# A change to a kernel

A Trainium2 kernel in raw Bass. Each change is traced through the code before it is run; then its result is given, and at the end why.

## The inputs

From the reference program:

~~~python
D_MODEL = 1024
BATCH = 1
SEQ = 256
DEPTH = 2
DEC_BATCH = 8
DEC_SEQ = 1
PAST_LEN = 256
PAGE_SIZE = 128
F32 = jnp.float32
EPS = 1e-6
POOL_WIDTH = D_MODEL // 4
POOL_GROUPS = 4
POOL_GROUP_WIDTH = POOL_WIDTH // POOL_GROUPS
POOL_WINDOWS = (2, 4, 8, 16)
POOL_PREV = max(POOL_WINDOWS) - 1
DIFF_HEADS = 4
DIFF_HEAD_DIM = D_MODEL // 16
DIFF_V_DIM = 2 * DIFF_HEAD_DIM
QK_WIDTH = DIFF_HEADS * 2 * DIFF_HEAD_DIM
ATTN_WIDTH = DIFF_HEADS * DIFF_V_DIM
Q_BLOCK = 128
SSM_WIDTH = D_MODEL // 4
SSM_GROUP_CH = 16
SSM_GROUPS = SSM_WIDTH // SSM_GROUP_CH
SSM_STATE = 64
DT_MIN = 0.001
DT_MAX = 0.1
IN_WIDTH = POOL_WIDTH + 2 * QK_WIDTH + ATTN_WIDTH + SSM_WIDTH
MIX_WIDTH = POOL_WIDTH + ATTN_WIDTH + SSM_WIDTH
NUM_BUCKETS = 32
MAX_EXACT = NUM_BUCKETS // 2
MAX_DISTANCE = 128
N_EXPERTS = 64
TOP_K = 8
N_EXPERT_GROUPS = 8
TOPK_GROUPS = 4
D_EXPERT = D_MODEL // 4
D_SHARED = D_EXPERT
ROUTED_SCALE = 2.5
kernel_name = 'hybrid_pool_diffattn_s5_moe_step'
~~~

The reference program's inputs, by name, type and shape:

~~~text
x_prompt: float32 [1, 256, 1024]
x_sample: float32 [8, 1, 1024]
cache_k: float32 [21, 2, 128, 4, 128]
cache_v: float32 [21, 2, 128, 4, 128]
state_pool: float32 [8, 2, 15, 256]
state_ssm_re: float32 [8, 2, 16, 64]
state_ssm_im: float32 [8, 2, 16, 64]
page_table: int32 [8, 2]
c_prompt: float32 [1, 1024]
c_sample: float32 [8, 1024]
rel_bias: float32 [32, 4]
w_ada: float32 [2, 1024, 6144]
b_ada: float32 [2, 6144]
norm1_g: float32 [2, 1024]
norm2_g: float32 [2, 1024]
final_g: float32 [1024]
w_in: float32 [2, 1024, 2048]
w_out: float32 [2, 1024, 1024]
pool_w: float32 [2, 4, 64, 64]
pool_scale: float32 [2, 256]
lam_q1: float32 [2, 64]
lam_k1: float32 [2, 64]
lam_q2: float32 [2, 64]
lam_k2: float32 [2, 64]
subln_g: float32 [2, 128]
ssm_a_re: float32 [2, 16, 64]
ssm_a_im: float32 [2, 16, 64]
ssm_log_dt: float32 [2, 16]
ssm_b_re: float32 [2, 16, 64, 16]
ssm_b_im: float32 [2, 16, 64, 16]
ssm_c_re: float32 [2, 16, 16, 64]
ssm_c_im: float32 [2, 16, 16, 64]
ssm_d: float32 [2, 256]
glu_w: float32 [2, 256, 256]
glu_b: float32 [2, 256]
router_w: float32 [2, 1024, 64]
router_bias: float32 [2, 64]
exp_w_gate: float32 [2, 64, 1024, 256]
exp_w_up: float32 [2, 64, 1024, 256]
exp_w_down: float32 [2, 64, 256, 1024]
shared_w_gate: float32 [2, 1024, 256]
shared_w_up: float32 [2, 1024, 256]
shared_w_down: float32 [2, 256, 1024]
~~~

## The kernel

This version passes the check below. Parts that the changes do not touch are left out, as marked.

~~~python
import math
import numpy as np
import concourse.bass as bass
from concourse import mybir
F32 = mybir.dt.float32
I32 = mybir.dt.int32
U32 = mybir.dt.uint32
ACT = mybir.ActivationFunctionType
ALU = mybir.AluOpType
AX = mybir.AxisListType
P = 128
D = 1024
KD = D // P
DEPTH = 2
NP_ = 256
NS = 8
T = NP_ + NS
# ... lines 18 to 24 left out
PROJ = IN_W // P
ORDER = [C_U, C_U + 1, *range(C_U)]
SG, SN, SCH = 16, 64, 16
SC = SG * SN // P
PAST, PAGE = 256, 128
PAGES = PAST // PAGE
ROWS = NS * HEADS * 2
NE, TOPK, NG, TOPG = 64, 8, 8, 4
PG = NE // NG
assert TOPK == 8 and PG == 8
SCALE_R = 2.5
SEG = 2048
ADA_SEGS, IN_SEGS, OUT_SEGS = 6 * D // 256, IN_W // 256, D // 256
WIDE_ADA, WIDE_IN = ADA_SEGS // 2, IN_SEGS // 2
ADA_FIRST = 4
ADA_IN = {ADA_FIRST: 5, ADA_FIRST + 1: 8, ADA_FIRST + 2: 11}
ADA_ATTN = ADA_FIRST + len(ADA_IN)
ADA_RING = ADA_ATTN + 1
ADA_LOAD = {ADA_FIRST: 1, ADA_FIRST + 1: 2, ADA_FIRST + 2: 3, ADA_FIRST + 3: 4}
# ... lines 44 to 46 left out
NARROW_OUT = 2 * (ADA_RING - ADA_FIRST)
NARROW_SHARED = NARROW_OUT + OUT_SEGS - 1
NARROW_FILLS = NARROW_SHARED + 1
assert WIDE_FILLS % 2 == 0 and NARROW_FILLS % 2 == 0
B = 64
# ... lines 52 to 65 stand in the diff
SPARE_STEPS = [n for n in range(NSTEP) if STEPS[n] >= NE]
MAIN_DOWN = [[n for n in range(r, NSTEP, NDOWN) if STEPS[n] < NE] for r in range(NDOWN)]
TOP = 16384
PAD = 4096
assert BLOCKS * B < TOP and T * TOPK < PAD
NEG = -1e30
ROUND = 12582912.0
# ... lines 73 to 78 left out
K_INV = K_ID + P
K_T = K_INV + 2 * NP_
K_HALF = K_T + NP_
# ... lines 82 to 91 left out
K_SPARE = K_FIRST + NE
K_DST = K_SPARE + NE
K_ROW = K_DST + 3 * TOPK
K_Y = K_ROW + DEPTH
K_SUM = K_Y + 1
K_END = K_SUM + 32
def shape_constants():
    c = np.zeros((P, K_END), np.float32)
    c[:, K_ID:K_ID + P] = np.eye(P)
    t = np.arange(NP_)
    for half in range(4):
        rows = slice(64 * (half % 2), 64 * (half % 2) + 64)
        cols = slice(K_INV + NP_ * (half // 2), K_INV + NP_ * (half // 2) + NP_)
        c[rows, cols] = 1.0 / np.minimum(WINDOWS[half], t + 1)
    c[:, K_T:K_T + NP_] = t
    for h in range(2):
        c[64 * h:64 * h + 64, K_HALF + h] = 1.0
    low = np.arange(NG)[None, :] < np.arange(NG)[:, None]
    c[:, K_LOW:K_LOW + NG * NG] = low.reshape(-1)
    row = np.arange(ROWS)
# ... lines 112 to 115 left out
    n = np.arange(PAST + 1)
    large = 16 + (np.log(np.maximum(n, 1).astype(np.float32) / 16) / math.log(8.0) * 16).astype(np.int32)
    bucket = np.where(n < 16, n, np.minimum(large, 31))
# ... lines 119 to 122 left out
        c[:, K_LAM + 2 * l + 1] = 1.0 - init
    c[:, K_ONE:K_ONE + P] = 1.0
    i = np.arange(P)
    c[:, K_BEFORE:K_BEFORE + P] = i[:, None] < i[None, :]
    e = np.arange(NE)
# ... lines 128 to 134 stand in the diff
    for q in range(4):
        c[32 * q + np.arange(32), K_SUM + np.arange(32)] = 1.0
    return c
class Signal:
    def __init__(self, sem, per_layer, first=0):
        self.sem, self.per_layer, self.first = sem, per_layer, first
    def by(self, layer, k):
        return layer * self.per_layer + self.first + k
    def parts(self):
        return [Signal(self.sem, self.per_layer, n) for n in range(self.per_layer)]
class Links:
    def __init__(self, eng, sem):
        self.eng, self.sem, self.made = eng, sem, 0
    def __call__(self, ins):
        self.wait(self.mark(ins))
    def mark(self, ins):
        self.made += 1
        ins.then_inc(self.sem, 1)
        return self.made
    def wait(self, link):
        self.eng.wait_ge(self.sem, link)
def program(nc, a, out):
# ... lines 157 to 164 left out
    def placed(name, of, first, shape, dt):
        return nc.alloc_sbuf_tensor_at(name, shape, dt, offset=places[of] + 4 * first)
# ... lines 167 to 170 left out
    cst = sb("cst", [P, K_END])
    xT = sb("xT", [P, KD, T])
    hT = sb("hT", [P, KD, T])
    projT = sb("projT", [P, PROJ, T])
    mixT = sb("mixT", [P, KD, T])
    wide = sb("wide", [P, 2, 2, SEG])
    narrow = sb("narrow", [P, 2, SEG])
    vbuf = sb("vbuf", [P, 4, PAGES, 512])
    kbuf = sb("kbuf", [P, 2, PAGES, 512])
    sinT = sb("sinT", [P, SC, NP_])
    cosT = sb("cosT", [P, SC, NP_])
    oT = sb("oT", [P, HEADS, T])
    rowsP = sb("rowsP", [P, 4, 512])
# ... lines 184 to 194 left out
    bbT = sb("bbT", [P, 2, 2, P])
# ... lines 196 to 231 left out
    hrows = nc.dram_tensor("hrows", (T, D), F32, kind="Internal").ap()
    yrows_k = nc.dram_tensor("yrows_k", (T * TOPK, D), F32, kind="Internal").ap()
    sgate = nc.dram_tensor("sgate", (NS, TOPK), F32, kind="Internal").ap()
    ident = cst[:, K_ID:K_ID + P]
    ones = cst[:, K_ONE:K_ONE + P]
    half = cst[:, K_HALF:K_HALF + 2]
    kspare = hT[:, :, :].rearrange("p k t -> p (k t)")[:, 0:2 * PAGES * 512].rearrange("p (j g n) -> p j g n", j=2, g=PAGES)
    kpages = [kbuf[:, 0], kbuf[:, 1], kspare[:, 0], kspare[:, 1]]
    vpages = [vbuf[:, 0], vbuf[:, 1], vbuf[:, 2], vbuf[:, 3], *kpages]
    xrows = projT[:, :, :].rearrange("p a b -> p (a b)")[:, 0:4 * D].rearrange("p (a b) -> p a b", a=4)
    skews = scratch[:, 0:HEADS * BUCKET_COLS].rearrange("p (h i) -> p h i", h=HEADS)
    modrow = scratch[:, 0:1024].rearrange("p (a b) -> p a b", a=2)
    modrow_late = placed("modrow_late", "cosT", 0, [P, 4, 512], F32)
# ... lines 245 to 250 left out
    vflat = vbuf[:, :, :, :].rearrange("p a g n -> p (a g n)")
# ... lines 252 to 262 left out
    pe64 = mixT[0:ROWS, 2:5, :].rearrange("p k t -> p (k t)")[:, 0:PAST + 1]
    comb = mixT[0:ROWS, 2:5, :].rearrange("p k t -> p (k t)")[:, 2 * T:2 * T + NS * HEADS]
    selb = oT[0:NS, :, :].rearrange("p a b -> p (a b)")[:, 0:NS * P].rearrange("p (b q) -> p b q", b=NS)
    relbs = placed("relbs", "mixT", HEADS * P, [32, NS, HEADS, 2], F32)
    relbw = mixT[0:32, :, :].rearrange("p a b -> p (a b)")[:, 0:HEADS * P].rearrange("p (h q) -> p h q", h=HEADS)
    span = 2 * (PREV + NP_)
    ue, win_a, win_b = (vflat[:, 2048 + n * span:2048 + (n + 1) * span].rearrange("p (c t) -> p c t", c=2) for n in range(3))
    pooled = mixT[:, 0:2, :]
    act_sh = scratch[:, 0:2 * T].rearrange("p (f t) -> p f t", f=2)
    scT = scratch[0:NE, 2 * T:3 * T]
    PICK = 3 * T
    pick_b = scratch[:, PICK:PICK + 3 * TOPK * BLOCKS].rearrange("p (t k b) -> p t k b", t=3, k=TOPK)
    ROW = PICK + 3 * TOPK * BLOCKS
    pick_a = [scratch[:, ROW:ROW + TOPK * B].rearrange("p (k r) -> p k r", k=TOPK),
              *(placed(f"pick_a{n}", "oT", TOPK * B * n, [P, TOPK, B], F32) for n in range(2))]
# ... lines 278 to 283 stand in the diff
    silu, act, actT = (scratch[:, PICK + 256 * n:PICK + 256 * n + 256].rearrange("p (n f) -> p n f", n=2) for n in range(3))
    raw_at = [("vbuf", 0), ("kbuf", 0), ("wide", 0), ("projT", 0), ("wide", 2 * SEG)]
    raw = [placed(f"raw{n}", of, first, [P, 2, SEG], F32) for n, (of, first) in enumerate(raw_at)]
    down_at = [("narrow", 0), ("mixT", 0), ("narrow", SEG), ("hT", 0)]
    dn = [placed(f"dn{n}", of, first, [P, 2, D], F32) for n, (of, first) in enumerate(down_at)]
    xg = [placed(f"xg{n}", "cosT", 512 * n, [P, 512], F32) if n < 4 else
          placed(f"xg{n}", "scratch", PICK + 768 + 512 * (n - 4), [P, 512], F32) if n < 6 else
          placed(f"xg{n}", "rowsS", (TOPK + 3) * NE + 512 * (n - 6), [P, 512], F32) for n in range(NX)]
    xTs = [placed(f"xTs{n}", "oT", 512 * n, [P, KD, 2, 32], F32) for n in range(2)]
    ytok = [placed(f"ytok{n}", "rowsP", 512 * n, [P, 512], F32) for n in range(NY)]
    htok = placed("htok", "projT", 0, [P, 3, D], F32)
    idx_x = placed("idx_x", "decS", 0, [P, BLOCKS], U32)
    idx_y = placed("idx_y", "stS", 0, [P, BLOCKS], U32)
    idx_w = placed("idx_w", "prodm", 0, [P, SPARE], U32)
    gk = placed("gk", "prodm", SPARE, [P, 3, TOPK], F32)
    gsel = placed("gsel", "qk", 0, [NS * TOPK, NS], F32)
# ... lines 300 to 308 stand in the diff
    beyond = cflat[:, 192:384].rearrange("p (t e) -> p t e", t=3)
    spares = cflat[:, 384:448]
# ... lines 311 to 316 stand in the diff
    pairs2 = cflat[:, 1376:1568].rearrange("p (t g e) -> p t g e", t=3, g=NG)
    g8 = cflat[:, 1568:1760].rearrange("p (t g e) -> p t g e", t=3, g=NG)
    start_loaded = sem("start_loaded")
    pages_loaded = sem("pages_loaded")
# ... lines 321 to 334 left out
    rows_copied, mag_in, crow_ready, lam_sums = sig("params_vector", 4).parts()
# ... lines 336 to 339 left out
    dt_ready, mag_ready, lam_exp = sig("params_scalar", 3).parts()
    angle_ready = sig("angle_ready", 1 + SC // 2)
    sines_ready = sig("sines_ready", 1 + SC // 2)
    ada_loaded = [sig(f"ada_loaded{q}", 32) for q in range(ADA_FIRST)]
    x_part = sig("x_part", KD)
    ada_made = sig("ada_made", 12)
    ada_copied = sig("ada_copied", 12)
    ada_turned = sig("ada_turned", 12)
    ada_late = sig("ada_late", WIDE_ADA - ADA_FIRST)
# ... lines 349 to 360 left out
    dec_turned, dec_weights, dec_o_turned, sam_made = sig("dec_tensor", 4).parts()
    dec_exp, dec_o_copied = sig("dec_scalar", 2).parts()
# ... lines 363 to 375 left out
    chosen_ready, sh_act, rows_ready, spare_ready, sh_added, gk_ready, gsel_ready, sam_added = \
        sig("route_vector", 8).parts()
# ... lines 378 to 387 left out
    gelu_ready, glu_gate = sig("ssm_scalar", 2).parts()
    pool_sample, st_ready, y_ready, ssm_mixed, dec_scored, dec_max, comb_ready, w32_ready, o_ready, o_root = \
        sig("mixer_vector", 10).parts()
    st_turned, glu_made = sig("ssm_tensor", 2).parts()
# ... lines 392 to 411 left out
    down_loaded = [sig(f"down_loaded{r}", 16 * len(MAIN_DOWN[r])) for r in range(NDOWN)]
    spare_raw = [sig(f"spare_raw{r}", 32 * SPARE // 2) for r in range(2)]
    spare_down = [sig(f"spare_down{r}", 16 * SPARE // 2) for r in range(2)]
    x_gathered = [sig(f"x_gathered{r}", 16 * NSTEP // NX) for r in range(NX)]
    y_scattered = [sig(f"y_scattered{r}", 16 * NSTEP // NY) for r in range(NY)]
    x_turned = sig("x_turned", NSTEP)
    gu_made = sig("gu_made", NSTEP)
    silu_ready = sig("silu_ready", NSTEP)
    act_ready = sig("act_ready", NSTEP)
    act_turned = sig("act_turned", NSTEP)
    actT_ready = sig("actT_ready", NSTEP)
    down_made = sig("down_made", NSTEP)
    y_copied = sig("y_copied", NSTEP)
    y_loaded = [[sig(f"y_loaded{g}_{t}", 16) for t in range(2)] for g in range(4)]
    ysam_loaded = sig("ysam_loaded", 16)
    y_summed = sig("y_summed", 2)
# ... lines 428 to 434 left out
    vlink, alink, plink = sem("vector_link"), sem("scalar_link"), sem("pool_link")
# ... lines 436 to 441 left out
    def down_at_step(layer, n):
        if STEPS[n] >= NE:
            o = SPARE_STEPS.index(n)
            return spare_down[o % 2].sem, spare_down[o % 2].by(layer, 16 * (o // 2 + 1))
        return down_loaded[n % NDOWN].sem, down_loaded[n % NDOWN].by(layer, 16 * (MAIN_DOWN[n % NDOWN].index(n) + 1))
    def gathered_at(layer, n):
        return x_gathered[n % NX].sem, x_gathered[n % NX].by(layer, 16 * (n // NX + 1))
    def scattered_at(layer, n):
# ... lines 450 to 456 stand in the diff
        return rowsP[:, 2 + q % 2, :] if q in ADA_IN else modrow_late[:, q % 4, :]
    def wide_at(layer, f):
        return wide_loaded[f % 2], 32 * (layer * (WIDE_FILLS // 2) + f // 2 + 1)
    def narrow_at(layer, f):
        return narrow_loaded[f % 2], 16 * (layer * (NARROW_FILLS // 2) + f // 2 + 1)
    def first_parameters(eng, layer, part=None):
        n0 = [0]
        def par(dst, src):
            n0[0] += 1
            if part is None or n0[0] - 1 in part:
# ... lines 467 to 479 left out
        assert n0[0] == N_FIRST, n0
    def mid_parameters(eng, layer, part=None):
        n0 = [0]
        def par(dst, src):
            n0[0] += 1
            if part is None or n0[0] - 1 in part:
# ... lines 486 to 494 left out
        assert n0[0] == N_MID, n0
    def late_parameters(eng, layer, part=None):
        n0 = [0]
        def par(dst, src):
            n0[0] += 1
            if part is None or n0[0] - 1 in part:
# ... lines 501 to 512 left out
        assert n0[0] == N_LATE, n0
    @block.sync
    def _(sp):
# ... lines 516 to 519 left out
        def half_block(t):
            return t.rearrange("p (k n) -> p k n", k=KD // 2)
        def block_columns(w, s, j):
            return w[:, 512 * s:512 * s + 512].rearrange("(k p) n -> p k n", p=P)[:, 4 * j:4 * j + 4]
        def load(sem_, dst, src):
# ... lines 525 to 531 stand in the diff
                sp.wait_ge(ada_made.sem, ada_made.by(layer, f - 2 - WIDE_IN + ADA_RING + 1))
        def wide_fill(layer, f):
            ada, win = a["w_ada"][layer], a["w_in"][layer]
            wait_wide(layer, f)
            for j in range(2):
                if f == 0:
                    sp.dma_start(seg(wide[:, 0, j]), columns(win, ORDER[2 * j] // 2)).then_inc(wide_loaded[0], 16)
                elif f < WIDE_IN:
                    first = ORDER[4 * f] * P
                    assert ORDER[4 * f:4 * f + 4] == list(range(ORDER[4 * f], ORDER[4 * f] + 4))
# ... lines 542 to 546 left out
        def early_ada(layer, q):
            for j in range(2):
                sp.dma_start(half_block(early_at(layer, q)[:, j]), block_columns(a["w_ada"][layer], q, j)).then_inc(ada_loaded[q].sem, 16)
        def narrow_ada(layer, q):
            if q > ADA_FIRST:
                sp.wait_ge(ada_made.sem, ada_made.by(layer, q))
            elif layer == 0:
                sp.wait_ge(ada_made.sem, ada_made.by(layer, 3))
            else:
                sp.wait_ge(x_ready.sem, x_ready.by(layer, 1))
            for j in range(2):
                sp.dma_start(half_block(narrow[:, j]), block_columns(a["w_ada"][layer], q, j)).then_inc(narrow_loaded[j], 16)
        load(start_loaded, cst[:, :], a["consts"])
# ... lines 560 to 566 left out
        for q in range(ADA_FIRST):
            early_ada(0, q)
        for layer in range(DEPTH):
            wout = a["w_out"][layer]
            for f in range(WIDE_OUT):
# ... lines 572 to 575 left out
                for q in range(ADA_FIRST, ADA_RING):
# ... lines 577 to 582 left out
            for f in range(OUT_SEGS - 1):
                if f < 2:
                    sp.wait_ge(ada_made.sem, ada_made.by(layer, ADA_RING))
                else:
                    sp.wait_ge(out_made.sem, out_made.by(layer, 2 * f))
                sp.dma_start(seg(narrow[:, f % 2]), columns(wout, f + 1)).then_inc(narrow_loaded[f % 2], 16)
# ... lines 589 to 591 left out
            def gate_up(n):
# ... lines 593 to 595 left out
                elif n == 1:
                    sp.wait_ge(ada_late.sem, ada_late.by(layer, WIDE_ADA - ADA_FIRST))
# ... lines 598 to 604 left out
                else:
                    sp.wait_ge(gu_made.sem, gu_made.by(layer, n - NRAW + 1))
                for j, name in enumerate(("exp_w_gate", "exp_w_up")):
                    sp.dma_start(raw[n % NRAW][:, j], a[name][layer, b].rearrange("(p k) n -> p (k n)", p=P))\
                        .then_inc(raw_loaded[n % NRAW].sem, 16)
            def down(n):
# ... lines 611 to 619 left out
                else:
                    sp.wait_ge(down_made.sem, down_made.by(layer, n - NDOWN + 1))
                sp.dma_start(dn[n % NDOWN][:, :, :].rearrange("p j n -> p (j n)"),
                             a["exp_w_down"][layer, b].rearrange("(p j) n -> p (j n)", p=P))\
                    .then_inc(down_loaded[n % NDOWN].sem, 16)
            for n in range(NSTEP + 2):
                if n < NSTEP and STEPS[n] < NE:
                    gate_up(n)
                if n == 1:
                    sp.wait_ge(out_made.sem, out_made.by(layer, 2 * (OUT_SEGS - 1)))
                    sp.dma_start(narrow[:, 1].rearrange("p (k n) -> p k n", k=2),
# ... lines 631 to 633 left out
                if n == PARAMS_STEP and layer + 1 < DEPTH:
                    sp.wait_ge(params_free, layer + 1)
                    sp.wait_ge(cache_stored, layer + 2)
                if n >= PARAMS_STEP and layer + 1 < DEPTH:
                    two = range(2 * (n - PARAMS_STEP), 2 * (n - PARAMS_STEP) + 2)
# ... lines 639 to 658 stand in the diff
            dst, n = (out["y_prompt"][0, P * t:P * t + P, :], P) if t < 2 else (out["y_sample"][:, 0, :], NS)
            sp.dma_start(dst, yrows[0:n, t, :]).then_inc(y_stored, 16)
        sp.wait_ge(y_stored, 48)
    @block.gpsimd
    def _(pool):
# ... lines 664 to 666 left out
        chain = Links(pool, plink)
# ... lines 668 to 673 left out
        gp.memset(placed("rowsS_all", "rowsS", 0, [P, 14 * P], F32)[:, :], 0.0)
# ... lines 675 to 688 left out
        for layer in range(DEPTH):
# ... lines 690 to 696 left out
            pool.wait_ge(ada_made.sem, ada_made.by(layer, ADA_FIRST))
# ... lines 698 to 701 left out
            chain(gp.tensor_copy(ue[:, :, PREV:], projT[:, C_POOL:C_POOL + 2, 0:NP_]))
            inv = cst[:, K_INV:K_INV + 2 * NP_].rearrange("p (c t) -> p c t", c=2)
# ... lines 704 to 712 left out
            gp.tensor_tensor(pooled[:, :, 0:NP_], pooled[:, :, 0:NP_], ue[:, :, PREV:], ALU.subtract)\
# ... lines 714 to 732 left out
            for n, name in enumerate(("k_prompt", "v_prompt")):
                o = out[name].rearrange("b l s h d -> b l s (h d)")
                for t in range(2):
                    store(o[0, layer, P * t:P * t + P, :], rowsP[:, 2 * n + t, :])
# ... lines 737 to 763 left out
            def scatter(n):
                b = STEPS[n]
                pool.wait_ge(y_copied.sem, y_copied.by(layer, n + 1))
                pool.indirect_dma_start(yrows_k.rearrange("t (h d) -> (t h) d", h=2),
                                        bass.IndirectOffsetOnAxis(ap=idx_y[:, b:b + 1], axis=0), ytok[n % NY][:, :], None,
                                        bounds_check=2 * T * TOPK - 1, oob_is_err=False).then_inc(y_scattered[n % NY].sem, 16)
# ... lines 770 to 788 left out
            for n in range(NSTEP):
# ... lines 790 to 793 left out
                if m < NSTEP and STEPS[m] >= NE:
                    pool.wait_ge(gu_made.sem, gu_made.by(layer, n + 1))
                    for j, name in enumerate(("exp_w_gate", "exp_w_up")):
                        spare_weights(name, raw[m % NRAW][:, j], m, spare_raw)
                if n == 8:
                    pool.wait_ge(gk_ready.sem, gk_ready.by(layer, 1))
                    load(sgate_moved.sem, sgate, gk[0:NS, 2, :])
# ... lines 801 to 811 left out
    def _(pe):
# ... lines 813 to 834 left out
        mm(ps[0:ROWS, 2, 0:PAST + 1], relbs[:, :, :, :].rearrange("p a b c -> p (a b c)"),
           cst[0:32, K_BKT:K_BKT + PAST + 1], start=True, stop=True).then_inc(start_ready, 1)
# ... lines 837 to 839 left out
        def sum_square(bank, parts, layer, k, done):
            pe.wait_ge(parts.sem, parts.by(layer, k + 1))
# ... lines 842 to 847 left out
        def ada(layer, q, bank):
# ... lines 849 to 851 left out
            elif q < ADA_RING:
                for j in range(2):
                    pe.wait_ge(*narrow_at(layer, 2 * (q - ADA_FIRST) + j))
# ... lines 855 to 864 left out
            ins.then_inc(ada_made.sem, 1)
# ... lines 866 to 899 left out
        for layer in range(DEPTH):
            def W(s, k=1):
                pe.wait_ge(s.sem, s.by(layer, k))
# ... lines 903 to 1235 left out
            def gate_up(n):
# ... lines 1237 to 1243 left out
                ins.then_inc(gu_made.sem, 1)
            def down(n):
# ... lines 1246 to 1256 left out
                ins.then_inc(down_made.sem, 1)
# ... lines 1258 to 1287 left out
            for c in range(KD):
                turn(ps[:, c, P:2 * P], ysum[1][:, P * c:P * c + P], P).then_inc(moe_turned.sem, 1)
# ... lines 1290 to 1301 left out
    def _(se):
        act_ = nc.scalar.activation
        chain = Links(se, alink)
# ... lines 1305 to 1312 left out
        def square(parts, done, layer):
            for k in range(KD):
                se.wait_ge(parts.sem, parts.by(layer, k + 1))
                act_(hT[:, k, :], xT[:, k, :], ACT.Square).then_inc(done.sem, 1)
        def ada_copy(layer, q, bank):
            se.wait_ge(ada_made.sem, ada_made.by(layer, q + 1))
# ... lines 1319 to 1340 left out
        def root(bank):
            act_(rstd[:, :], ps[:, bank, 0:T], ACT.Sqrt, bias=epsilon, scale=1.0 / D).then_inc(sd_ready.sem, 1)
        def shift(layer, first, c0):
            for k in range(KD):
                se.wait_ge(h_scaled.sem, h_scaled.by(layer, first + k + 1))
                act_(hT[:, k, 0:NP_], hT[:, k, 0:NP_], ACT.Identity, bias=modT[:, c0 + k, 0:1]).then_inc(h_ready.sem, 1)
        def sines(layer, p):
# ... lines 1348 to 1351 left out
            act_(cosT[:, 2 * p:2 * p + 2, :], a1, ACT.Sin, bias=quarter, scale=-1.0).then_inc(sines_ready.sem, 1)
# ... lines 1353 to 1363 left out
        for layer in range(DEPTH):
            def W(s, k=1):
                se.wait_ge(s.sem, s.by(layer, k))
# ... lines 1367 to 1381 left out
            for i, c in enumerate(ORDER):
                W(proj_made, i + 1)
                act_(projT[:, c, :], ps[:, i % 2, 0:T], ACT.Copy).then_inc(proj_copied.sem, 1)
# ... lines 1385 to 1393 left out
                if i == 1:
                    W(b_turned)
                    act_(bbT[:, :, :, :].rearrange("p a b c -> p (a b c)"), ps[:, 7, :], ACT.Copy).then_inc(cb_copied.sem, 1)
# ... lines 1397 to 1400 left out
                elif i in (9, 10):
                    n = i - 9
                    W(pool_made, n + 1)
                    act_(mixT[:, n, :], ps[:, 7, 0:T], ACT.Copy, scale=pT[:, R_PS + n:R_PS + n + 1]).then_inc(pool_mixed.sem, 1)
# ... lines 1405 to 1482 left out
            for k in range(KD):
                W(out_added, k + 1)
                act_(hT[:, k, :], xT[:, k, :], ACT.Square).then_inc(squares_2.sem, 1)
# ... lines 1486 to 1529 left out
    def _(dve):
        v = nc.vector
        ts, tt, stt, cp = v.tensor_scalar, v.tensor_tensor, v.scalar_tensor_tensor, v.tensor_copy
        chain = Links(dve, vlink)
# ... lines 1534 to 1554 left out
        def norm_scale(A, B, done):
            if B is None:
                for k in range(KD):
                    stt(hT[:, k, :], xT[:, k, :], A[:, k:k + 1], rstd[:, :], ALU.mult, ALU.mult).then_inc(done, 1)
# ... lines 1559 to 1563 left out
            for k in range(KD):
                stt(hT[:, k, 0:NP_], xT[:, k, 0:NP_], A[:, k, 0:1], rstd[:, 0:NP_], ALU.mult, ALU.mult).then_inc(done, 1)
        S = lambda n: sp_[:, n, :]
# ... lines 1567 to 1587 left out
        def prepare_angle(layer):
# ... lines 1589 to 1597 left out
            ts(S(4), S(4), -3.1415925, 3.1415925, ALU.max, ALU.min).then_inc(angle_ready.sem, 1)
# ... lines 1599 to 1644 left out
        def modulate(layer):
            dve.wait_ge(ada_turned.sem, ada_turned.by(layer, ADA_FIRST))
            tt(modT[:, 0:16, :], ps[:, 2, 0:16 * NC].rearrange("p (a b) -> p a b", b=NC),
               pT[:, R_BADA:R_BADA + 16].unsqueeze(2).to_broadcast([P, 16, NC]), ALU.add).then_inc(mod_ready.sem, 1)
# ... lines 1649 to 1651 left out
        def angles(layer, p):
# ... lines 1653 to 1667 left out
            ts(a0, a0, -3.1415925, 3.1415925, ALU.max, ALU.min).then_inc(angle_ready.sem, 1)
# ... lines 1669 to 1675 left out
        for layer in range(DEPTH):
            def W(s, k=1):
                dve.wait_ge(s.sem, s.by(layer, k))
# ... lines 1679 to 1730 left out
            def pool_samples():
# ... lines 1732 to 1743 left out
                tt(pooled[:, :, NP_:T], pooled[:, :, NP_:T], projT[:, 0:2, NP_:T], ALU.subtract).then_inc(pool_sample.sem, 1)
# ... lines 1745 to 1761 left out
            def biased_scores(n):
# ... lines 1763 to 1772 left out
                v.tensor_reduce(sm[:, 12 + 2 * (n % 2):14 + 2 * (n % 2)], s, AX.X, ALU.min).then_inc(negmax.sem, 1)
# ... lines 1774 to 1789 left out
            for b in range(NS):
# ... lines 1791 to 1801 left out
                if b == 3:
                    W(glu_gate)
                    tt(mixT[:, 6:8, :], zv, gv, ALU.mult).then_inc(ssm_mixed.sem, 1)
# ... lines 1805 to 1807 left out
            ts(sm[0:ROWS, 9:10], sm[0:ROWS, 8:9], -1.0, None, ALU.mult).then_inc(dec_max.sem, 1)
# ... lines 1809 to 1832 left out
            tt(modT[:, 16:40, :], modT[:, 16:40, :],
               pT[:, R_BADA + 16:R_BADA + 40].unsqueeze(2).to_broadcast([P, 24, NC]), ALU.add).then_inc(mod_ready.sem, 1)
# ... lines 1835 to 1840 left out
            for h in range(HEADS):
                W(o_spread, h + 1)
                stt(mixT[:, 2 + h, :], ps[:, SPREAD_BANK[h], 0:T], sm[:, 7:8], oT[:, h, :], ALU.mult, ALU.mult)\
                    .then_inc(attn_mixed.sem, 1)
            for c in range(KD):
# ... lines 1846 to 1848 left out
                chain(stt(xT[:, c, 0:NP_], ps[:, OUT_BANK[c % 4], 0:NP_], g[:, 0:1], xT[:, c, 0:NP_], ALU.mult, ALU.add))
# ... lines 1850 to 1856 left out
            def copy_y(n):
                W(down_made, n + 1)
                if n >= NY:
                    dve.wait_ge(*scattered_at(layer, n - NY))
                cp(ytok[n % NY][:, :], ps[:, 5 + n % 2, :]).then_inc(y_copied.sem, 1)
# ... lines 1862 to 1864 left out
            W(ada_late, WIDE_ADA - ADA_FIRST)
            tt(modT[:, 40:48, :], modT[:, 40:48, :],
               pT[:, R_BADA + 40:R_BADA + 48].unsqueeze(2).to_broadcast([P, 8, NC]), ALU.add).then_inc(mod_ready.sem, 1)
# ... lines 1868 to 1872 left out
            chain(tt(biased[:, :, :], scr[:, :, :], rbias[:, :].unsqueeze(1).to_broadcast([P, 3, NE]), ALU.add))
# ... lines 1874 to 1878 left out
            low = cst[:, K_LOW:K_LOW + NG * NG].rearrange("p (i j) -> p i j", i=NG)
            for t in range(3):
                me = g1[:, t, :].unsqueeze(2).to_broadcast([P, NG, NG])
                other = g1[:, t, :].unsqueeze(1).to_broadcast([P, NG, NG])
                tt(pairs[:, t], other, me, ALU.is_gt)
                ins = tt(pairs2[:, t], other, me, ALU.is_equal)
# ... lines 1885 to 1888 left out
            chain(tt(pairs[:, :, :, :], pairs[:, :, :, :], pairs2[:, :, :, :], ALU.add))
            chain(v.tensor_reduce(rank[:, :, :], pairs[:, :, :, :], AX.X, ALU.add))
            chain(ts(rank[:, :, :], rank[:, :, :], float(TOPG), NEG, ALU.is_ge, ALU.mult))
            chain(tt(masked[:, :, :].rearrange("p t (g e) -> p (t g) e", g=NG), biased[:, :, :].rearrange("p t (g e) -> p (t g) e", g=NG),
                     rank[:, :, :].rearrange("p t g -> p (t g)").unsqueeze(2).to_broadcast([P, 3 * NG, PG]), ALU.add))
# ... lines 1894 to 1899 left out
            ts(chosen[:, 0:2, :], masked[:, 0:2, :], 2 * NEG, None, ALU.is_le)
            ts(chosen[0:NS, 2, :], masked[0:NS, 2, :], 2 * NEG, None, ALU.is_le).then_inc(chosen_ready.sem, 1)
# ... lines 1902 to 1907 left out
            chain(ts(spares, counts, float(B + 1), None, ALU.is_ge))
            for j in range(2, -(-T // B)):
                chain(stt(spares, counts, float(j * B + 1), spares, ALU.is_ge, ALU.add))
            chain(v.tensor_tensor_scan(spare_upto, ones[:, 0:NE], spares, 0.0, ALU.mult, ALU.add))
            chain(tt(spares, spare_upto, spares, ALU.subtract))
            chain(stt(spare_row, spares, float(B), cst[:, K_SPARE:K_SPARE + NE], ALU.mult, ALU.add))
            tt(order[:, :, :], cst[:, K_FIRST:K_FIRST + NE].unsqueeze(1).to_broadcast([P, 3, NE]), place, ALU.subtract)
            chain(stt(beyond[:, :, :], place, float(B), spare_row.unsqueeze(1).to_broadcast([P, 3, NE]), ALU.is_ge, ALU.mult))
            chain(tt(order[:, :, :], order[:, :, :], beyond[:, :, :], ALU.subtract))
            chain(tt(order[:, :, :], order[:, :, :], chosen[:, :, :], ALU.mult))
            for t in range(3):
                ins = v.max(t8[:, t, :], order[:, t, :])
            chain(ins)
# ... lines 1921 to 1929 stand in the diff
                   p8[0:n, t, :].unsqueeze(2).to_broadcast([n, TOPK, B]), ALU.is_equal)
                chain(tt(pick_b[0:n, t], iota[0:n, 0:BLOCKS].unsqueeze(1).to_broadcast([n, TOPK, BLOCKS]),
                         b8[0:n, t, :].unsqueeze(2).to_broadcast([n, TOPK, BLOCKS]), ALU.is_equal))
                tt(pick_b[0:n, t], pick_b[0:n, t], dst8[0:n, t, :].unsqueeze(2).to_broadcast([n, TOPK, BLOCKS]), ALU.mult)\
# ... lines 1934 to 1939 left out
            chain(ts(idx_f, table, 1.0 / TOPK, PAD / TOPK - 0.4375, ALU.mult, ALU.add))
            chain(ts(idx_f, idx_f, ROUND, ROUND, ALU.add, ALU.subtract))
            for q in range(4):
                ins = ts(idx_x[32 * q:32 * q + 32, :], idx_f[32 * (q // 2):32 * (q // 2) + 32, :], 2.0, float(q % 2), ALU.mult, ALU.add)
            ins.then_inc(rows_ready.sem, 1)
            ts(idx_y[:, :], table, 2.0, cst[:, K_Y:K_Y + 1], ALU.mult, ALU.add)
            chain(tt(spare_is, spare_upto.unsqueeze(1).to_broadcast([P, SPARE, NE]),
                     iota[:, 0:SPARE].unsqueeze(2).to_broadcast([P, SPARE, NE]), ALU.is_le))
            chain(v.tensor_reduce(spare_e, spare_is, AX.X, ALU.add))
            ts(idx_w[:, :], spare_e, float(P), cst[:, K_ROW + layer:K_ROW + layer + 1], ALU.mult, ALU.add)\
                .then_inc(spare_ready.sem, 1)
            def turn_x(n):
                dve.wait_ge(*gathered_at(layer, n))
                if n >= 2:
                    W(gu_made, n - 1)
# ... lines 1955 to 1959 left out
            links = [None, None]
            def gates(t):
                if t < 0:
                    dve.wait_ge(cache_stored, layer + 2)
                    chain(ts(kept, order[:, :, :], 0.0, None, ALU.is_gt))
                    chain(tt(scr[:, :, :], scr[:, :, :], kept, ALU.mult))
                    chain(v.tensor_reduce(gsum[:, :], scr[:, :, :], AX.X, ALU.add))
                    chain(ts(gsum[:, :], gsum[:, :], 1e-30, None, ALU.max))
                    chain(v.reciprocal(gsum[:, :], gsum[:, :]))
                    for u in range(3):
                        ins = ts(scr[:, u, :], scr[:, u, :], gsum[:, u:u + 1], SCALE_R, ALU.mult, ALU.mult)
                    chain(ins)
                    return
# ... lines 1973 to 1983 stand in the diff
                activate(n)
                if n >= 1:
                    copy_y(n - 1)
# ... lines 1987 to 1992 stand in the diff
                    chain(tt(shared_s, shared_s, modT[:, 40:48, 1:NC], ALU.mult))
                    tt(xT[:, :, NP_:T], xT[:, :, NP_:T], shared_s, ALU.add)
                if 1 <= n <= 4:
                    gates(n - 2)
# ... lines 1997 to 2004 left out
                elif layer + 1 < DEPTH and n == PREP_STEP + 8:
                    prepare_late(layer + 1)
                elif layer + 1 < DEPTH and n == PREP_STEP + 10:
                    prepare_lam(layer + 1)
# ... lines 2009 to 2029 stand in the diff
                    tmp = rstd[:, 0:KD * NS].rearrange("p (c b) -> p c b", c=KD)
                    chain(tt(tmp, ps[:, :, NP_:T], modT[:, 40:48, 1:NC], ALU.mult))
                    tt(xT[:, :, NP_:T], xT[:, :, NP_:T], tmp, ALU.add).then_inc(sam_added.sem, 1)
            for c in range(KD):
                W(moe_turned, c + 1)
                stt(xT[:, c, 0:NP_], ps[:, c, 0:NP_], modT[:, 40 + c, 0:1], xT[:, c, 0:NP_], ALU.mult, ALU.add).then_inc(x_part.sem, 1)
# ... lines 2036 to 2041 left out
OUTPUTS = [
    ("y_prompt", (1, NP_, D)), ("y_sample", (NS, 1, D)),
# ... lines 2044 to 2050 left out
def kernel(**inputs):
# ... lines 2052 to 2054 left out
    arrays, ins = {}, {}
    for name, x in [*inputs.items(), ("consts", shape_constants())]:
        x = np.ascontiguousarray(x)
        arrays[f"in_{name}"] = x
        ins[name] = nc.dram_tensor(f"in_{name}", x.shape, mybir.dt.from_np(x.dtype), kind="ExternalInput").ap()
# ... lines 2060 to 2063 left out
~~~

## The check

Each version is built for the chip and then run in the instruction-level simulator with its race detector on. The run must end, and the outputs must be finite and agree with the reference within bounds. A version can fail by a data race, a semaphore race, a deadlock, NaN or inf, wrong values, a read of memory that it has not written, or a refusal by the build. The simulator fills memory that was never written with NaN and refuses most reads of bytes that still belong to an earlier tile.

## Change 1, to the kernel above

~~~diff
--- before.py
+++ after.py
@@ -52,14 +52,16 @@
 SPARE = T * TOPK // (B + 1)
 BLOCKS = NE + SPARE
 assert NE // 2 == SPARE == 32
-SPARE_AT = [(int(f"{s:05b}"[::-1], 2) + 4) % SPARE for s in range(SPARE)]
+SPARE_AT = [(9 * s + 2) % SPARE for s in range(SPARE)]
 STEPS = [b for e in range(NE) for b in ([e, NE + SPARE_AT.index(e // 2)] if e % 2 == 1 else [e])]
 assert sorted(STEPS) == list(range(BLOCKS))
 NSTEP = len(STEPS)
 NRAW, NDOWN, NX, NY = 5, 4, 8, 4
 STEP_OF_RAW = [max(range(r, NSTEP, NRAW)) for r in range(NRAW)]
-assert STEP_OF_RAW[2] < STEP_OF_RAW[4] < NSTEP - 1
-EARLY_RAW = [1, 2, 3, 4]
+assert STEP_OF_RAW == [95, 91, 92, 93, 94]
+EARLY_RAW = [[1, 2, 3, 4], [2, 3, 4, 0]]
+PARTS_AFTER = [NSTEP - TOPK + 2 * g + 1 for g in range(TOPK // 2)]
+assert STEP_OF_RAW[1] <= PARTS_AFTER[0] + 2 and [n % NDOWN for n in range(NSTEP - NDOWN, NSTEP)] == list(range(NDOWN))
 OUT_BANK, SPREAD_BANK = [5, 7, 0, 1], [2, 3, 4, 6]
 PARAMS_STEP, PREP_STEP = 16, 40
 MAIN_RAW = [[n for n in range(r, NSTEP, NRAW) if STEPS[n] < NE] for r in range(NRAW)]
@@ -128,7 +130,7 @@
     c[:, K_FIRST:K_FIRST + NE] = TOP - B * e
     c[:, K_SPARE:K_SPARE + NE] = B * (NE - 1 - e)
     token = P * np.arange(3)[None, :, None] + i[:, None, None]
-    c[:, K_DST:K_DST + 3 * TOPK] = (TOPK * token + np.arange(TOPK) - PAD).reshape(P, -1)
+    c[:, K_DST:K_DST + 3 * TOPK] = (TOPK * token + 0 * np.arange(TOPK) - PAD).reshape(P, -1)
     for l in range(DEPTH):
         c[:, K_ROW + l] = P * NE * l + i
     c[:, K_Y] = 2 * PAD + i // 64
@@ -278,6 +280,7 @@
     order = placed("order", "bbT", 0, [P, 3, NE], F32)
     spare_upto = placed("spare_upto", "bbT", 3 * NE, [P, NE], F32)[:, :]
     spare_e = placed("spare_e", "bbT", 4 * NE, [P, SPARE], F32)[:, :]
+    rank8 = placed("rank8", "bbT", 4 * NE + SPARE, [P, 3, TOPK], F32)[:, :, :]
     kept = placed("kept", "rowsS", 0, [P, 3, NE], F32)[:, :, :]
     gate_of = placed("gate_of", "rowsS", 3 * NE, [P, TOPK, NE], F32)[:, :, :]
     spare_is = scratch[:, PICK:PICK + SPARE * NE].rearrange("p (o e) -> p o e", o=SPARE)
@@ -300,9 +303,9 @@
     gflat = placed("gflat", "qk", NS, [NS * TOPK, 1], F32)
     shared_p = rowsP[:, :, :].rearrange("p a b -> p (a b)").rearrange("p (c t) -> p c t", c=KD)
     shared_s = i0t[:, 0]
-    ysum = [placed("ysum0", "cosT", 0, [P, D], F32), placed("ysum1", "rowsP", D, [P, D], F32)]
+    ysum = [placed(f"ysum{t}", "cosT", D * t, [P, D], F32) for t in range(2)]
     ysam = placed("ysam", "rowsP", 0, [NS * TOPK, D], F32)
-    ypart_at = [("narrow", 0), ("narrow", SEG), ("vbuf", 0), ("vbuf", SEG), ("mixT", 0), ("hT", 0), ("kbuf", 0), ("sinT", 0)]
+    ypart_at = [("kbuf", 0), ("sinT", 0), ("narrow", 0), ("mixT", 0), ("narrow", SEG), ("kbuf", SEG), ("hT", 0), ("projT", 0)]
     ypart = [[placed(f"ypart{t}{g}", *ypart_at[2 * g + t], [P, 2, D], F32) for g in range(4)] for t in range(2)]
     cflat = cosT[:, :, :].rearrange("p a b -> p (a b)")
     chosen = cflat[:, 0:192].rearrange("p (t e) -> p t e", t=3)
@@ -311,6 +314,7 @@
     spare_row = cflat[:, 448:512]
     o8, b8, p8 = (cflat[:, 512 + 24 * n:536 + 24 * n].rearrange("p (t k) -> p t k", t=3) for n in range(3))
     idx_f = cflat[:, 592:592 + BLOCKS]
+    spare_n, spare_m, when8 = (cflat[:, 1376 + 24 * n:1400 + 24 * n].rearrange("p (t k) -> p t k", t=3) for n in range(3))
     biased = cflat[:, 800:992].rearrange("p (t e) -> p t e", t=3)
     masked = cflat[:, 992:1184].rearrange("p (t e) -> p t e", t=3)
     pairs = cflat[:, 1184:1376].rearrange("p (t g e) -> p t g e", t=3, g=NG)
@@ -450,7 +454,7 @@
         return y_scattered[n % NY].sem, y_scattered[n % NY].by(layer, 16 * (n // NY + 1))
     block = keep(nc.Block())
     def early_at(layer, q):
-        return narrow if (layer, q) == (0, 2) else raw[EARLY_RAW[q]]
+        return narrow if (layer, q) == (0, 2) else raw[EARLY_RAW[layer][q]]
     def modrow_at(q):
         if q < ADA_FIRST:
             return modrow[:, q % 2, :]
@@ -525,7 +529,7 @@
             sp.dma_start(dst, src, allow_slow_non_contiguous=True).then_inc(sem_, 16)
         def wait_wide(layer, f):
             if f < 2:
-                sp.wait_ge(ada_made.sem, ada_made.by(layer, (2, 4)[f]))
+                sp.wait_ge(ada_made.sem, ada_made.by(layer, ((2, 4), (1, 3))[layer][f]))
             elif f < WIDE_IN + 2:
                 sp.wait_ge(proj_made.sem, proj_made.by(layer, 4 * (f - 1)))
             else:
@@ -639,20 +643,39 @@
                     first_parameters(sp, layer + 1, two)
                     mid_parameters(sp, layer + 1, [m - N_FIRST for m in two])
                     late_parameters(sp, layer + 1, [m - N_FIRST - N_MID for m in two])
-            if layer + 1 < DEPTH:
-                for q in range(ADA_FIRST):
-                    sp.wait_ge(gu_made.sem, gu_made.by(layer, STEP_OF_RAW[EARLY_RAW[q]] + 1))
-                    early_ada(layer + 1, q)
-            for r in range(NY):
-                sp.wait_ge(y_scattered[r].sem, y_scattered[r].by(layer + 1, 0))
             ytok_k = yrows_k.rearrange("(t k) n -> t k n", k=TOPK)
-            sp.dma_start(ysam[:, :], yrows_k[TOPK * NP_:TOPK * T, :]).then_inc(ysam_loaded.sem, 16)
-            for g in range(4):
-                if g == 3 and layer + 1 < DEPTH:
-                    sp.wait_ge(ada_made.sem, ada_made.by(layer + 1, 1))
+            def scattered(upto):
+                for n in range(upto - NY + 1, upto + 1):
+                    sp.wait_ge(*scattered_at(layer, n))
+            def parts(g):
+                scattered(PARTS_AFTER[g])
+                if g == 0:
+                    sp.wait_ge(gu_made.sem, gu_made.by(layer, STEP_OF_RAW[1] + 1))
+                elif g == 1:
+                    sp.wait_ge(down_made.sem, down_made.by(layer, NSTEP - 2))
+                elif g == 2:
+                    sp.wait_ge(down_made.sem, down_made.by(layer, NSTEP - 1))
+                else:
+                    sp.wait_ge(down_made.sem, down_made.by(layer, NSTEP))
+                    if layer + 1 < DEPTH:
+                        sp.wait_ge(ada_made.sem, ada_made.by(layer + 1, 2))
                 for t in range(2):
                     sp.dma_start(ypart[t][g][:, :, :],
                                  ytok_k[P * t:P * t + P, 2 * g:2 * g + 2, :]).then_inc(y_loaded[g][t].sem, 16)
+            def next_ada(q):
+                if layer + 1 < DEPTH:
+                    sp.wait_ge(gu_made.sem, gu_made.by(layer, STEP_OF_RAW[EARLY_RAW[layer + 1][q]] + 1))
+                    early_ada(layer + 1, q)
+            parts(0)
+            next_ada(0)
+            next_ada(1)
+            parts(1)
+            next_ada(2)
+            next_ada(3)
+            parts(2)
+            scattered(NSTEP - 1)
+            sp.dma_start(ysam[:, :], yrows_k[TOPK * NP_:TOPK * T, :]).then_inc(ysam_loaded.sem, 16)
+            parts(3)
         yrows = projT[:, :, :].rearrange("p a b -> p (a b)")[:, 0:3 * D].rearrange("p (a b) -> p a b", a=3)
         for t in range(3):
             sp.wait_ge(last["copied"], 2 * t + 2)
@@ -1921,9 +1944,19 @@
             chain(ts(o8, t8[:, :, :], -1.0, float(TOP), ALU.mult, ALU.add))
             chain(ts(b8, o8, 1.0 / B, -(B - 1) / (2 * B), ALU.mult, ALU.add))
             chain(ts(b8, b8, ROUND, ROUND, ALU.add, ALU.subtract))
+            ts(spare_n, b8, 9.0 / SPARE, -(9.0 * NE - 2) / SPARE - (SPARE - 1) / (2 * SPARE), ALU.mult, ALU.add)
+            ts(spare_m, b8, 17.0, -(18.0 * NE - 5.5), ALU.mult, ALU.add)
             chain(stt(p8, b8, -float(B), o8, ALU.mult, ALU.add))
+            chain(ts(spare_n, spare_n, ROUND, ROUND, ALU.add, ALU.subtract))
+            chain(stt(spare_m, spare_n, -2.0 * SPARE, spare_m, ALU.mult, ALU.add))
+            chain(stt(when8, b8, float(NE), spare_m, ALU.is_ge, ALU.mult))
+            chain(tt(when8, when8, b8, ALU.add))
+            chain(tt(pairs[:, :, :, :], when8.unsqueeze(3).to_broadcast([P, 3, TOPK, TOPK]),
+                     when8.unsqueeze(2).to_broadcast([P, 3, TOPK, TOPK]), ALU.is_gt))
+            chain(v.tensor_reduce(rank8, pairs[:, :, :, :], AX.X, ALU.add))
             iota = cst[:, K_T:K_T + P]
-            dst8 = cst[:, K_DST:K_DST + 3 * TOPK].rearrange("p (t k) -> p t k", t=3)
+            dst8 = cflat[:, 1448:1472].rearrange("p (t k) -> p t k", t=3)
+            tt(dst8, rank8, cst[:, K_DST:K_DST + 3 * TOPK].rearrange("p (t k) -> p t k", t=3), ALU.add)
             for t in range(3):
                 n = P if t < 2 else NS
                 tt(pick_a[t][0:n, :, :], iota[0:n, 0:B].unsqueeze(1).to_broadcast([n, TOPK, B]),
@@ -1973,11 +2006,29 @@
                 chain(tt(gate_of, order[:, t, :].unsqueeze(1).to_broadcast([P, TOPK, NE]),
                          t8[:, t, :].unsqueeze(2).to_broadcast([P, TOPK, NE]), ALU.is_equal))
                 chain(tt(gate_of, gate_of, scr[:, t, :].unsqueeze(1).to_broadcast([P, TOPK, NE]), ALU.mult))
-                ins = v.tensor_reduce(gk[:, t, :], gate_of, AX.X, ALU.add)
+                chain(v.tensor_reduce(kept[:, 0, 0:TOPK], gate_of, AX.X, ALU.add))
+                move = kept[:, 1, :].rearrange("p (a b) -> p a b", a=TOPK)
+                chain(tt(move, cst[:, K_T:K_T + TOPK].unsqueeze(2).to_broadcast([P, TOPK, TOPK]),
+                         rank8[:, t, :].unsqueeze(1).to_broadcast([P, TOPK, TOPK]), ALU.is_equal))
+                chain(tt(move, move, kept[:, 0, 0:TOPK].unsqueeze(1).to_broadcast([P, TOPK, TOPK]), ALU.mult))
+                ins = v.tensor_reduce(gk[:, t, :], move, AX.X, ALU.add)
                 if t == 2:
                     ins.then_inc(gk_ready.sem, 1)
                 else:
                     chain(ins)
+            def sum_parts(t, g):
+                W(y_loaded[g][t], 16)
+                for k in (2 * g, 2 * g + 1):
+                    part, gate = ypart[t][g][:, k % 2, :], gk[:, t, k:k + 1]
+                    if k == 0:
+                        link = ts(ysum[t][:, :], part, gate, None, ALU.mult)
+                    else:
+                        chain.wait(links[t])
+                        link = stt(ysum[t][:, :], part, gate, ysum[t][:, :], ALU.mult, ALU.add)
+                    if k < TOPK - 1:
+                        links[t] = chain.mark(link)
+                    else:
+                        link.then_inc(y_summed.sem, 1)
             for n in range(2):
                 turn_x(n)
             for n in range(NSTEP):
@@ -1987,6 +2038,8 @@
                 copy_actT(n)
                 if n + 2 < NSTEP:
                     turn_x(n + 2)
+                else:
+                    sum_parts(n + 2 - NSTEP, 0)
                 if n == 0:
                     W(sh_copied, KD)
                     tt(xT[:, :, 0:NP_], xT[:, :, 0:NP_], shared_p, ALU.add).then_inc(sh_added.sem, 1)
@@ -2009,21 +2062,10 @@
             copy_y(NSTEP - 1)
             W(sgate_moved, 32)
             ts(gsel[:, :], cst[0:NS * TOPK, K_AB:K_AB + NS], gflat[:, :], None, ALU.mult).then_inc(gsel_ready.sem, 1)
-            for g in range(TOPK // 2):
+            for g in range(1, TOPK // 2):
                 for t in range(2):
-                    W(y_loaded[g][t], 16)
-                    for k in (2 * g, 2 * g + 1):
-                        part, gate = ypart[t][g][:, k % 2, :], gk[:, t, k:k + 1]
-                        if k == 0:
-                            link = ts(ysum[t][:, :], part, gate, None, ALU.mult)
-                        else:
-                            chain.wait(links[t])
-                            link = stt(ysum[t][:, :], part, gate, ysum[t][:, :], ALU.mult, ALU.add)
-                        if k < TOPK - 1:
-                            links[t] = chain.mark(link)
-                        else:
-                            link.then_inc(y_summed.sem, 1)
-                if g == 1:
+                    sum_parts(t, g)
+                if g == 2:
                     if layer + 1 < DEPTH:
                         modulate(layer + 1)
                     W(sam_made)
~~~

### Trace

1. Hunks in diff order.
   - Host tables: `SPARE_AT`, `EARLY_RAW` per layer, `PARTS_AFTER`, two asserts; `K_DST` loses its slot term.
   - New names: `rank8` in bbT; `spare_n, spare_m, when8` in cosT at 1376.
   - `ysum1` moves from rowsP to cosT 1024; `ypart_at` is reassigned.
   - `early_at` and `wait_wide` become per layer.
   - SP's tail: `parts(g)`, `next_ada(q)`, `scattered(upto)` replace one wait on all scatters.
   - DVE: rank computation, `dst8` in cosT 1448, permuted `gk`, `sum_parts`, with group 0 moved into the step loop and `modulate` moved to g == 2.

2. Do the host asserts hold? 9 is odd, so `(9 * s + 2) % 32` is a permutation and `STEPS` sorts to range(96). With NRAW 5 the last steps per ring are r0 95, r1 91, r2 92, r3 93, r4 94, as asserted. `PARTS_AFTER` = 89, 91, 93, 95; 91 <= 91 holds, and 92..95 mod 4 is 0..3. The build passes these.

3. Does `when8` follow `STEPS`? Spare block 64+s runs just after expert e = 2((9s+2)%32)+1. `spare_n` is (9s+2)/32 − 31/64 rounded: remainder 0 gives −0.484 and 31 gives +0.484 about the quotient, so it is a floor. `spare_m` before correction is 17(64+s) − 1146.5 = 17s − 58.5. Then `when8` = 64+s+17s−58.5−64n = 2((9s+2)%32)+1.5, between e and e+1. For b < 64, `is_ge` gives 0 and `when8` = b. All values are exact in fp32. The order is right.

4. Does the rank agree on both sides? `pairs[k][j]` = when[k] > when[j], summed over j, gives 0..7. `dst8` = 8·token + rank − PAD. In `gates`, `move[a][b]` is (a == rank[b])·gate[b], summed over b, so `gk` slot a holds the gate of rank a. `gk`, `sgate` and the scattered rows share that order. Closed.

5. Are the new DVE temporaries safe? `spare_n..dst8` occupy cosT 1376:1472, inside `pairs2` (1376:1568), whose last printed read is `chain(tt(pairs..., pairs2..., ALU.add))`. `pairs` has 3·64 = 192 elements, exactly 3·8·8. `spare_n` and `spare_m` are complete before use because the chained `p8` op follows them on the same FIFO engine. `dst8` is unchained, but the chained `pick_b` compare comes after it and before the multiply that reads it. rank8 is bbT 288:312 of 512, after `spare_e` (256:288). Operands are SBUF fp32 throughout. `kept` is reused only after its own chained readers. Closed.

6. Is a rank's row written before `parts(g)` reads it? Eight distinct steps mean rank r runs at step 88+r or earlier, and rank 2g+1 at 89+2g = `PARTS_AFTER[g]` or earlier. `scattered(89)` waits on 86..89, one per ring; `copy_y(n)` waits for scatter n−4, so each count includes all earlier trips. Later scatters in flight write other rows. Closed on actual addresses.

7. Does the in-loop sum deadlock? At n = 94 DVE waits `y_loaded[0][0]`. `parts(0)` needs scatters up to 89 and `gu_made` 92. copy_y(89) ran at DVE n = 90. Nothing printed makes these wait on DVE n = 94. The pool loop's hidden lines are not judged.

8. Does `ysum` hit live data? `ysum0` covers xg0 and xg1, `ysum1` covers xg2 and xg3 (cosT has 8·256 = 2048 elements). Their last steps are 88..91, while `turn_x(95)` was already issued on DVE at n = 93. The body of `turn_x` is left out, but nothing printed conflicts.

9. `ypart` placement, each 2048 floats per partition (SEG = 2048): g0 kbuf 0 and sinT 0; g1 narrow 0 and mixT 0; g2 narrow SEG and kbuf SEG; g3 hT 0 and projT 0. What lies at kbuf + 2048? `kbuf = sb("kbuf", [P, 2, PAGES, 512])` has 2·2·512 = 2048 elements, so that offset is past its end. `sinT` is allocated on the next line, and `raw1` is a [P, 2, SEG] tile of 4096 at ("kbuf", 0), which needs kbuf followed by sinT. So ("kbuf", SEG) is sinT 0: `ypart[1][2]` and `ypart[1][0]` are the same bytes.

10. Is the second fill ordered after the first is consumed? The reader is `sum_parts(n + 2 - NSTEP, 0)` with t = 1, at DVE n = 95, after `activate(95)`, `copy_y(94)` and `copy_actT(95)`. The writer is `parts(2)`, behind `scattered(93)` and `down_made` 95, meaning steps up to 94.
    - Scatter 93 needs copy_y(93), done at DVE n = 94.
    - down step 94 precedes copy_y(94), which precedes the reader.
    - In layer 0, `next_ada(3)` on SP also waits `gu_made` 96, the gate/up product of step 95, which is before `activate(95)`.
    - In layer 1 `next_ada` does nothing.
    None of these signals comes from DVE after `sum_parts(1, 0)`. The first printed one that would is y_copied of step 95, reached through `scattered(NSTEP - 1)`, which SP waits on only after `parts(2)`. SP therefore may issue the DMA into sinT while DVE still has to read, or is reading, the g0 part. This is an unordered write after read.

11. Is there also an order between the two DMAs into sinT? SP never waits `y_loaded[0][1]`; only DVE does. The Trainium skill's DMA page states that two DMAs through the same engine are not ordered without a completion-semaphore wait. DVE's wait on it sits in the same late `sum_parts(1, 0)`, so the write after write is unordered as well.

12. Other fills. `parts(0)` waits `gu_made` 92, after raw1's last step 91. `parts(1)` waits steps through 93, freeing dn0 and dn1. narrow SEG is dn2, last step 94, covered by `down_made` 95. hT is dn3, step 95, covered by 96. projT holds raw3, whose next-layer q = 1 is consumed at `ada_made` 2. ysam in rowsP comes after all scatters. For layer 1, wide 0 is q 0 (`ada_made` 1) and wide 2·SEG is q 2 (`ada_made` 3), matching `(1, 3)`. These close.

13. Forecast: ranks, gates and row timing hold. The one fault found is the shared sinT half: group 2 is loaded for t = 1 over group 0's part with nothing ordering it after the DVE read or the first DMA. It is present in both layers on every schedule as a missing edge, so the race detector should report it before wrong values matter. The remaining doubt is the unseen body of `sb` and whether kbuf and sinT are truly adjacent, which raw1's size strongly supports.

Verdict before the run: it fails with a data race (chance of passing: 7 in 100).

### Result

The version failed with a data race.

~~~text
RaceCondition: Single-core race (core 0)
WRITE(ypart12_98) without proper synchronization with prior op READ(ypart10_96) which is DVE instruction #1232, but this WRITE is only synchronized with DVE instructions through #1226. The current op is SDMA packets on HWDGE queue of SP (qSPDynamicHW) engines 0,1,2,3,4,5,6,7,8,9,10,11,12,13,14,15 (#301 on engine 0).
Prior Instruction I-14143 : DVE TensorScalarPtr wait:S[y_loaded0_1]>=16 out=[dt.float32@ysum1_90_set:[[1024, 128], [1, 1024]]] in=[dt.float32@ypart10_96_set:[[2048, 128], [1, 1024]], dt.float32@gk_86_set+8:[[24, 128], [1, 1]]] op0=AluOpType.mult reverse0=False op1=AluOpType.bypass reverse1=False apply_transpose=False is_tensor_scalar_addr=False is_scalar_tensor_tensor=False is_tensor_tensor_scan=False negate_second_output=False  update:S[vector_link]++1
Current Instruction I-573 :  SP DMACopy out=[dt.float32@ypart12_98_set:[[2048, 128], [1, 2048]]] in=[dt.float32@yrows_k_set+1052672:[[8192, 128], [1, 2048]]] queue=qSPDynamicHW mode=Copy oob_is_err=True cce_op=AluOpType.bypass single_packet=False ant_dge_precooked=True  update:S[y_loaded2_1]+=16
~~~

## Trying a fix

Steps 9 and 10 found it: `ypart12_98` at ("kbuf", SEG) shares sinT with `ypart10_96`. The DVE read is #1232, the SP write's knowledge ends at #1226. The repair must supply a half whose reader has finished, plus a signal proving it: kbuf 0 and `y_copied` of step 94.

~~~diff
--- before.py
+++ after.py
@@ -306,5 +306,5 @@
     ysum = [placed(f"ysum{t}", "cosT", D * t, [P, D], F32) for t in range(2)]
     ysam = placed("ysam", "rowsP", 0, [NS * TOPK, D], F32)
-    ypart_at = [("kbuf", 0), ("sinT", 0), ("narrow", 0), ("mixT", 0), ("narrow", SEG), ("kbuf", SEG), ("hT", 0), ("projT", 0)]
+    ypart_at = [("kbuf", 0), ("sinT", 0), ("narrow", 0), ("mixT", 0), ("narrow", SEG), ("kbuf", 0), ("hT", 0), ("projT", 0)]
     ypart = [[placed(f"ypart{t}{g}", *ypart_at[2 * g + t], [P, 2, D], F32) for g in range(4)] for t in range(2)]
     cflat = cosT[:, :, :].rearrange("p a b -> p (a b)")
@@ -656,4 +656,5 @@
                 elif g == 2:
                     sp.wait_ge(down_made.sem, down_made.by(layer, NSTEP - 1))
+                    sp.wait_ge(y_copied.sem, y_copied.by(layer, NSTEP - 1))
                 else:
                     sp.wait_ge(down_made.sem, down_made.by(layer, NSTEP))
~~~

`sum_parts(0, 0)` reads kbuf at n = 94, after its `y_loaded` wait; `copy_y(94)` follows at n = 95. Waiting for its increment therefore orders both the read and the first DMA before the refill. `copy_y(94)` needs nothing from `parts(2)`, so no cycle of waits appears. sinT is no longer refilled. The remaining risk is a second fault behind left-out lines, such as next-layer page loads or PE order around the moved tiles. Chance of passing: 82 in 100.

The patched version passed the check.

The run confirms that kbuf 0 with the added `y_copied` wait satisfies the check; nothing was run on a chip. It cures the fault: the refill now follows the last read of its bytes. Neither hunk was tested alone. Group 2's t = 0 load into `narrow` SEG also waits for `copy_y(94)`, an order that its own place does not need, since `down_made` 95 already covers the last use of that place. Keeping sinT and waiting for `y_copied` of step 95, which follows `sum_parts(1, 0)` on DVE, would by the printed lines give the order too; it was not run.

## Why change 1 failed

The rule comes from the message: a write over bytes needs an order after their earlier read. A wait on another instruction's semaphore supplies it only if that instruction comes after the read.

Before the change the eight `ypart` places were disjoint, so no group refilled bytes that another group's sum still had to read.

A chip has the same missing order, so it could sum group 2's rows as group 0's; not run there.

The trace in hindsight. The failure forecast was right. Steps 9 and 10 decided it, and the message settles the adjacency doubt of step 13 by naming exactly this pair. Step 11's unordered pair of DMA writes is not named by the message; it is likely. In the patched version the reused half is kbuf 0, and DVE waits for its first load before the read that `copy_y(94)` follows, so both orders reach SP. Steps 7 and 8 leaned on left-out lines (pool loop, body of `turn_x`); the patched version keeps both the in-loop sum and the new `ysum` places.

To carry over. When buffers are re-placed by base name and offset, convert each to a start and length against the allocation sizes, since an offset equal to a buffer's length lands on its neighbour. Then, for any two that coincide, look for a signal to the second one's writer from the first one's last reader, or from an instruction ordered after that reader.
